# A change to a kernel

A Trainium2 kernel in raw Bass. Each change is traced through the code before it is run; then its result is given, and at the end why.

## The inputs

From the reference program:

~~~python
D_MODEL = 1024
BATCH = 1
SEQ = 512
DEPTH = 1
D_POOL = D_MODEL // 2
POOL_WINDOWS = (2, 4, 8, 16)
N_POOL_GROUPS = len(POOL_WINDOWS)
POOL_GROUP_DIM = D_POOL // N_POOL_GROUPS
V_HEAD_DIM = 64
N_HEADS = (D_MODEL // 2) // V_HEAD_DIM
D_ATTN = N_HEADS * V_HEAD_DIM
D_MIX = D_POOL + D_ATTN
QK_NOPE_DIM = 64
QK_ROPE_DIM = 32
QK_DIM = QK_NOPE_DIM + QK_ROPE_DIM
Q_LORA_RANK = D_MODEL // 4
KV_LORA_RANK = D_MODEL // 8
ROPE_THETA = 10000.0
Q_BLOCK = 128
D_IN_PROJ = D_POOL + Q_LORA_RANK + KV_LORA_RANK + QK_ROPE_DIM
N_EXPERTS = 32
TOP_K = 4
D_EXPERT = D_MODEL
SWIGLU_ALPHA = 1.702
SWIGLU_LIMIT = 7.0
MOE_BLOCK = 128
RMS_EPS = 1e-6
H_A = 4
DK_A = 128
DV_A = 128
W_A = H_A * DV_A
CONV_W = 4
CHUNK = 64
H_B = 4
R_KV = 128
DV_B = 128
W_B = H_B * DV_B
H_IDX = 8
D_IDX = 64
TOPK_MAX = 256
N_BUCKETS = 32
MAX_EXACT = 16
MAX_DIST = 128
EPS = 1e-6
SPLITS = (3 * W_A, W_A, H_A, H_A, H_B * R_KV, R_KV, W_B, H_IDX * D_IDX, D_IDX, H_IDX)
D_IN = 3792
def setup_inputs(seed=0):
    out = dict(first_inputs(seed))
    for name, value in second_inputs(seed + 1).items():
        if name != "x":
            out[name + "_2"] = value
    return out
def setup_inputs(seed=0):
    import zlib
    import numpy as np
    out = dict(_drawn_inputs(seed))
    spreads = {}
    factors = {'b_gate_up': 8.0,
     'b_down': 8.0,
     'b_ada_2': 4.433,
     'g_gdn_2': 14.35,
     'g_kv_2': 8.0,
     'rel_bias_2': 2.917,
     'g_post_2': 3.882}
    for name, (base, spread) in spreads.items():
        noise = np.random.default_rng([zlib.crc32(name.encode()), seed]).standard_normal(out[name].shape)
        drawn = base * np.exp(spread * noise) if base else spread * noise
        out[name] = __import__('jax').numpy.asarray(drawn.astype(out[name].dtype))
    for name, factor in factors.items():
        out[name] = (out[name] * factor).astype(out[name].dtype)
    return out
~~~

## The kernel

This version passes the check below. Parts that the changes do not touch are left out, as marked.

~~~python
import math
from contextlib import ExitStack
import numpy as np
import concourse.bass as bass
from concourse import mybir
P = 128
F32, BF16, F16 = mybir.dt.float32, mybir.dt.bfloat16, mybir.dt.float16
F32R = mybir.dt.float32r
I32, U32 = mybir.dt.int32, mybir.dt.uint32
ALU = mybir.AluOpType
ACT = mybir.ActivationFunctionType
AX = mybir.AxisListType.X
S, D = 512, 1024
T, KT = S // P, D // P
EPS = 1e-6
NEG = -1.0e30
# ... lines 17 to 29 left out
HA, HB, HI, DI = 4, 4, 8, 64
# ... lines 31 to 44 left out
_at = 0
for _name, _n in (("ident", P), ("ones", P), ("upper", P), ("strict", P), ("negmask", P), ("iota", P),
                  ("token", T), ("freq", 1), ("phase", 1), ("sign", 1), ("base0", E), ("iota16", MAX_EXTRA),
                  ("poolinv", 4 * 16)):
# ... lines 49 to 54 stand in the diff
    part, free = p[:, None], p[None, :]
    def put(name, value, n):
        c[:, CON[name]:CON[name] + n] = value
    put("ident", part == free, P)
    put("ones", 1.0, P)
    put("upper", part <= free, P)
    put("strict", part < free, P)
    put("negmask", np.where(free <= part, 0.0, NEG), P)
    put("iota", free, P)
    put("token", part + P * np.arange(T)[None, :], T)
    half = ROPE // 2
    freq = (np.float32(10000.0) ** (-np.arange(half, dtype=np.float32) / np.float32(half))).astype(np.float32)
    put("freq", freq[p % half][:, None], 1)
    put("sign", np.where(p % ROPE < half, -1.0, 1.0)[:, None], 1)
    put("base0", P * np.arange(E)[None, :], E)
# ... lines 70 to 82 stand in the diff
    large = 16 + (np.log(nf / np.float32(16)) / np.float32(math.log(8.0)) * np.float32(16)).astype(np.int32)
    bucket = np.where(n < 16, n, np.minimum(large, BUCKETS - 1))
    onehot = (bucket[None, :] == np.arange(BUCKETS)[:, None]).astype(np.float32)
    return c, levels, onehot
class Place:
# ... lines 88 to 92 left out
    def take(self, *shape, dt=F32, parts=P):
        n = int(np.prod(shape))
        words = n if dt not in (BF16, F16) else (n + 1) // 2
        assert self.at + words <= self.end, (self.at, words, self.end)
        ap = self.base[0:parts, self.at:self.at + words]
        self.at += words
        if dt != F32:
            ap = ap.bitcast(dt)
        if len(shape) == 2:
            ap = ap.rearrange("p (a b) -> p a b", a=shape[0])
        if len(shape) == 3:
            ap = ap.rearrange("p (a b c) -> p a b c", a=shape[0], b=shape[1])
        return ap
RING = CHUNKS * 2048
REST = 28632
PARTS_AT = REST - 2 * (PARTS - EARLY) * 2048
def build(nc, a, out):
    with ExitStack() as ctx:
        sems, stages = {}, []
        def sig(name):
            if name not in sems:
                sems[name] = nc.alloc_semaphore(f"{name}_{len(stages)}")
            return sems[name]
# ... lines 116 to 120 left out
        ring = ctx.enter_context(nc.sbuf_tensor("ring", [P, RING], F32))
        rest = ctx.enter_context(nc.sbuf_tensor("rest", [P, REST], F32))
        base = {"ring": nc.sbuf_base - 4 * (RING + REST), "rest": nc.sbuf_base - 4 * REST}
        def rounded(name, where, at, n):
            return nc.alloc_sbuf_tensor_at(name, [P, n], F32R, offset=base[where] + 4 * at)[:]
# ... lines 126 to 128 left out
        parts = [rounded(f"part{n}", where, at, 2048) for n, (where, at) in enumerate(places)]
        hi = parts[0:EARLY] + parts[2 * EARLY:EARLY + PARTS]
        lo = parts[EARLY:2 * EARLY] + parts[EARLY + PARTS:]
        bank = [ctx.enter_context(nc.psum_tensor(f"bank{n}", [P, 512], F32)) for n in range(8)]
# ... lines 133 to 152 left out
        m["free"] = keep.at
        m["h2_dram"] = nc.dram_tensor("h2_rows", [S, D], F32, kind="Internal").ap()
        m["y_dram"] = nc.dram_tensor("expert_rows", [BLOCKS * P, D], F32, kind="Internal").ap()
        m["bias_dram"] = nc.dram_tensor("bias_by_distance", [HB, S + P], F32, kind="Internal").ap()
# ... lines 157 to 171 left out
    def link(self, ins):
        self.n += 1
        ins.then_inc(self.sem, 1)
        self.eng.wait_ge(self.sem, self.n)
def newton(nc, chain, y, v, tmp):
    chain.link(nc.vector.scalar_tensor_tensor(out=tmp, in0=v, scalar=-0.5, in1=y, op0=ALU.mult, op1=ALU.mult))
    chain.link(nc.vector.tensor_tensor(tmp, tmp, y, ALU.mult))
    return nc.vector.scalar_tensor_tensor(out=y, in0=tmp, scalar=1.5, in1=y, op0=ALU.add, op1=ALU.mult)
def first_block(nc, a, m):
    sig, bank, ring, rest, x = m["sig"], m["bank"], m["ring"], m["rest"], m["x"]
    keep = Place(rest, m["first_free"], REST)
    ident, ones = con(m, "ident", P), con(m, "ones", P)
# ... lines 184 to 208 left out
    var, inv, tmp = keep.take(S), keep.take(S), keep.take(S)
# ... lines 210 to 237 left out
    SCALE = QK ** -0.5
# ... lines 239 to 243 left out
    with nc.Block() as block:
# ... lines 245 to 303 left out
        def _(pool):
# ... lines 305 to 316 left out
            for g in range(GROUPS):
# ... lines 318 to 330 left out
                nc.gpsimd.tensor_tensor(pa, pa, uT[:, g, :], ALU.subtract).then_inc(sig("pool_diff"), 1)
        @block.scalar
        def _(act):
# ... lines 334 to 377 left out
            for i in range(N_ATT):
# ... lines 379 to 381 left out
                nc.scalar.activation(probs[:, i % 2, 0:keys(i)], bank[i % 2][:, 0:keys(i)], ACT.Exp,
                                     bias=rowmax[:, i:i + 1], scale=SCALE,
# ... lines 384 to 417 left out
        def _(pe):
            pe.wait_ge(sig("con_loaded"), 16)
            pe.wait_ge(sig("vec_loaded"), 16 * 13)
            nc.tensor.transpose(bank[7][:, 0:NVEC], vec[0:NVEC, :], ident[0:NVEC, 0:NVEC]).then_inc(sig("vec_turned"), 1)
# ... lines 422 to 492 left out
            def scores(i):
# ... lines 494 to 497 left out
                nc.tensor.matmul(bank[i % 2][:, q0:q0 + P], ident_b, negmask_b, start=False, stop=True, skip_group_check=True).then_inc(sig("scores_ready"), 1)
# ... lines 499 to 520 left out
            for i in range(N_ATT + 2):
# ... lines 522 to 525 left out
                if i - 2 in POOL_TURNS:
                    g = POOL_TURNS.index(i - 2)
                    pe.wait_ge(sig("pool_squared"), g + 1)
                    nc.tensor.matmul(bank[7][:], ones, sq[:, g % 2, :], start=(g == 0), stop=(g == GROUPS - 1), skip_group_check=True).then_inc(sig("pool_summed"), 1)
# ... lines 530 to 588 left out
        def _(dve):
# ... lines 590 to 599 left out
            V.tensor_copy(strict_b, con(m, "strict", P))
# ... lines 601 to 638 left out
            V.scalar_tensor_tensor(out=lat[:, 0, :], in0=lat[:, 0, :], scalar=col(m, "g_kv"), in1=inv, op0=ALU.mult, op1=ALU.mult).then_inc(sig("kv_norm"), 1)
# ... lines 640 to 666 left out
            for i in range(N_ATT + 2):
# ... lines 668 to 678 left out
                if i == POOL_NORM_TURN + 2:
                    root(3, inv, var, tmp)
                    for g in range(GROUPS):
                        V.scalar_tensor_tensor(out=mixT[:, g, :], in0=mixT[:, g, :], scalar=col(m, "g_out_pool", g), in1=inv, op0=ALU.mult, op1=ALU.mult).then_inc(sig("mixT_pool"), 1)
# ... lines 683 to 734 left out
            for c in range(EARLY):
                dve.wait_ge(sig("first_hi"), c + 1)
                V.tensor_tensor(m["lo"][c], ring[:, c * 2048:(c + 1) * 2048], m["hi"][c].bitcast(F32), ALU.subtract).then_inc(sig("first_lo"), 1)
# ... lines 738 to 743 left out
            V.tensor_tensor(m["gates"], best[:, :, 0:TOPK], spread(best[:, :, 0], TOPK), ALU.subtract).then_inc(sig("best_ready"), 1)
# ... lines 745 to 795 left out
def repeat(ap, n):
    return ap.unsqueeze(1).broadcast_to([ap.shape[0], n] + list(ap.shape[1:]))
def load_chunk(sp, a, m, e, c, slot, signal="chunk_loaded"):
# ... lines 799 to 824 left out
        for n, part in enumerate(("_hi", "_lo")):
# ... lines 826 to 833 left out
def experts(nc, a, m):
    sig, bank, ring = m["sig"], m["bank"], m["ring"]
# ... lines 836 to 839 left out
    ident, iota = con(m, "ident", P), con(m, "iota", P)
# ... lines 841 to 855 left out
    def make_lo(eng, e, c):
        eng.wait_ge(sig("hi_ready"), CHUNKS * e + c + 1)
        pool = c in POOL_CHUNKS
        (nc.gpsimd if pool else nc.vector).tensor_tensor(lo[c % PARTS], raw(c), hi[c % PARTS].bitcast(F32), ALU.subtract).then_inc(sig("pool_lo_ready" if pool else "lo_ready"), 1)
    def flat(ap, h):
        return ap[:, 4 * h:4 * h + 4, :].rearrange("p k n -> p (k n)")
    with nc.Block() as block:
# ... lines 863 to 1043 left out
        def _(dve):
# ... lines 1045 to 1068 left out
            def rows_lo(n):
                for h in range(2):
                    dve.wait_ge(sig(f"xT_hi{h}"), n)
                    V.tensor_tensor(flat(xT_lo, h), bank[5 - h][:], flat(xT_hi, h).bitcast(F32), ALU.subtract).then_inc(sig(f"xT_lo{h}"), 1)
            def act_lo(h, n):
                dve.wait_ge(sig(f"actT_hi{h}"), n)
                V.tensor_tensor(flat(actT_lo, h), bank[4 + h][:], flat(actT_hi, h).bitcast(F32), ALU.subtract).then_inc(sig(f"actT_lo{h}"), 1)
# ... lines 1076 to 1102 left out
            V.tensor_tensor(b_rem[0:96, :], b_raw[0:96, :], b_gu[0:96, :], ALU.subtract).then_inc(sig("b_rem0"), 1)
# ... lines 1104 to 1107 left out
            V.tensor_tensor(b_rem[64:96, :], b_rem[64:96, :], b_gu[64:96, :], ALU.subtract).then_inc(sig("b_rem1"), 1)
# ... lines 1109 to 1120 left out
def extra_experts(nc, a, m):
    sig, bank, ring, f = m["sig"], m["bank"], m["ring"], m["f"]
    ident, iota = con(m, "ident", P), con(m, "iota", P)
# ... lines 1124 to 1126 left out
    with nc.Block() as block:
# ... lines 1128 to 1177 left out
        def _(pe):
            n = extra_blocks(pe, m)
            pe.sem_inc(sig("X_down_done"), 1)
            with pe.If(n > 0):
                with pe.Fori(0, n) as j:
# ... lines 1183 to 1189 left out
                    for h in range(2):
                        for k in range(4):
                            ins = nc.tensor.transpose(bank[4 + h][:, k * P:(k + 1) * P], xg[:, (4 * h + k) * P:(4 * h + k + 1) * P], ident)
# ... lines 1193 to 1195 left out
                    for h in range(2):
                        for g in range(2):
                            o = g * DE + h * 512
                            nc.tensor.matmul(bank[2 * h + g][:], m["pick"][0:96, bass.ds(e, 1)].broadcast_to([96, P]), m["b_gu"][0:96, o:o + 512], start=True, stop=False, skip_group_check=True)
                        for c in range(4):
                            w = ring[:, (4 * h + c) * 2048:(4 * h + c + 1) * 2048].rearrange("p (k g n) -> p k g n", k=2, g=2)
                            pe.wait_ge(sig(f"X_chunk_loaded{4 * h + c}"), 32 * j + 32)
                            for k in range(2):
                                for g in range(2):
                                    ins = nc.tensor.matmul(bank[2 * h + g][:], xT[:, 2 * c + k, :], w[:, k, g, :], start=False, stop=(c == 3 and k == 1), skip_group_check=True)
                        ins.then_inc(sig(f"X_gate_up_done{h}"), 1)
                    for h in range(2):
                        pe.wait_ge(sig(f"X_act_ready{h}"), j + 1)
                        for k in range(4):
                            ins = nc.tensor.transpose(bank[4 + h][:, k * P:(k + 1) * P], act_[:, h, k * P:(k + 1) * P], ident)
                        ins.then_inc(sig(f"X_act_turned{h}"), 1)
                    pe.wait_ge(sig("X_index_ready"), j + 1)
                    for c in range(4):
# ... lines 1214 to 1217 left out
                        for k in range(2):
                            for q in range(2):
                                ins = nc.tensor.matmul(bank[6 + q][:], actT[:, 2 * c + k, :], w[:, k, q * 512:(q + 1) * 512],
                                                       start=(c == 0 and k == 0), stop=(c == 3 and k == 1), skip_group_check=True)
# ... lines 1222 to 1244 left out
def second_block(nc, a, m, out):
    sig, bank, ring, rest, x = m["sig"], m["bank"], m["ring"], m["rest"], m["x"]
    ident, ones, upper = con(m, "ident", P), con(m, "ones", P), con(m, "upper", P)
    strict, negmask = con(m, "strict", P), con(m, "negmask", P)
# ... lines 1249 to 1251 left out
    LT, AT, kg, qgT, u_sb, wT = (front.take(T, HA, P) for _ in range(6))
    state = LT[:, 0].rearrange("p h n -> p (h n)").rearrange("p (h n) -> p h n", h=HA)
    v_new = LT[:, 1]
# ... lines 1255 to 1258 left out
    inverse, inverseT = mid.take(T, HA, P), mid.take(T, HA, P)
    mid = Place(ring, 3 * 4096, 4 * 4096)
    mixT = mid.take(KT, S)
    back = Place(ring, 4 * 4096, RING)
# ... lines 1263 to 1277 stand in the diff
    q_bT, oT = over_rows.take(HB, S), over_rows.take(HA, S)
    ikT, ckvT, ckv = keep.take(S), keep.take(S), keep.take(T, P)
    score = [None] + [keep.take((t + 1) * P) for t in range(1, T)]
    relu = keep.take(2, S)
# ... lines 1282 to 1284 left out
    var, inv, tmp = keep.take(S), keep.take(S), keep.take(S)
    bias = keep.take(HB, S)
# ... lines 1287 to 1289 left out
    beta, g, gc, eg, egl, gl, bg, s1, s2, s3 = (keep.take(T, 4) for _ in range(10))
# ... lines 1291 to 1298 left out
    bias_row = rest[0:HB, m["first_free"] + 3200:m["first_free"] + 3200 + S + P]
    bias_sum, logits, probs = relu, taps[:, :, 0:S], square
    SCALE_B = P ** -0.5
    N_B = T * HB
    def heads(b):
# ... lines 1304 to 1309 stand in the diff
    with nc.Block() as block:
        @block.sync
        def _(sp):
# ... lines 1313 to 1320 left out
            for n in range(2, len(GROUPS2)):
                if n >= 3:
                    sp.wait_ge(sig("tile_done"), 4 * (n - 2) + (1 if n > 3 else 0))
                load_columns(sp, a, m, n).then_inc(sig(f"slot_loaded{n % 3}"), 16)
                if n == 2:
# ... lines 1326 to 1331 left out
                    for h in range(HB):
                        src = bass.AP(m["bias_dram"].tensor, h * (S + P), [[1, P], [1, S]])
                        sp.dma_start(bias[:, h, :], src).then_inc(sig("bias_loaded"), 16)
# ... lines 1335 to 1341 stand in the diff
            sp.wait_ge(sig("kv_turned"), T)
            for k in range(KT):
                if k == 6:
                    sp.wait_ge(sig("inverseT_step"), 7 * T)
# ... lines 1346 to 1351 left out
        def _(pool):
# ... lines 1353 to 1367 left out
            for i in range(2):
                for t in range(T):
                    c = slice(t, t + 1)
                    pool.wait_ge(sig(f"squares{i}"), t + 1)
                    chain.link(nc.gpsimd.tensor_scalar(ssv[:, c], (ss, ss2)[i][:, c], 1.0 / D, EPS, ALU.mult, ALU.add))
                    root_of(ssv[:, c], (ssi, sst)[i][:, c]).then_inc(sig(f"root{i}"), 1)
            pool.wait_ge(sig("var_ready"), 1)
# ... lines 1375 to 1398 stand in the diff
                if i >= 2:
                    pool.wait_ge(sig("logits_ready"), i - 1)
                else:
                    pool.wait_ge(sig("bias_turned"), HB)
                    pool.wait_ge(sig("chosen"), 3)
                mask = negmask if t == 0 else score[t]
                nc.gpsimd.tensor_tensor(bias_sum[:, i % 2, 0:n], bias[:, h, 3 * P - t * P:3 * P - t * P + n], mask, ALU.add).then_inc(sig("bias_sum_ready"), 1)
# ... lines 1406 to 1409 left out
        def _(act):
# ... lines 1411 to 1424 left out
            for k in range(KT):
                act.wait_ge(sig("hT_turned"), k + 1)
                A.activation(hT[:, k, :], bank[k % 2][:], ACT.Identity, bias=m["mod_shift"][:, k:k + 1], scale=m["mod_scale"][:, k:k + 1]).then_inc(sig("hT_ready"), 1)
            act.wait_ge(sig("bias_row_done"), 1)
            A.activation(bias_row[:, 0:S], bank[7][0:HB, :], ACT.Copy)
            A.activation(bias_row[:, S:S + P], bank[6][0:HB, 0:P], ACT.Copy).then_inc(sig("bias_row_ready"), 1)
            for n in range(5):
                act.wait_ge(sig("tile_done"), n + 1)
# ... lines 1433 to 1473 left out
            for n in range(12):
                act.wait_ge(sig("tile_done"), 6 + n)
# ... lines 1476 to 1479 left out
                if n >= 1 and n - 1 < 8:
                    rsqrt(n, inv, var)
            for n in range(12):
                i = 17 + n
                act.wait_ge(sig("tile_done"), i + 1)
# ... lines 1485 to 1493 left out
            for h in range(HB):
                act.wait_ge(sig("bias_done"), h + 1)
                A.activation(bias[:, h, :], bank[4 + h % 2][:], ACT.Copy).then_inc(sig("bias_turned"), 1)
            for t in range(T):
                act.wait_ge(sig("diff_ready"), t + 1)
                if t >= 2:
                    act.wait_ge(sig("qg_ready"), t - 1)
                A.activation(decay_row[:, t % 2], bank[0 + 4 * (t % 2)][:].rearrange("p (h n) -> p h n", h=HA), ACT.Exp).then_inc(sig("decay_row_ready"), 1)
                A.activation(diff[:, t % 2], diff[:, t % 2], ACT.Exp).then_inc(sig("decay_ready"), 1)
                A.activation(egl[:, t, :], egl[:, t, :], ACT.Exp).then_inc(sig("egl_ready"), 1)
                if t == 0:
# ... lines 1505 to 1516 stand in the diff
            for i in range(N_B):
                t = i // HB
                n = (t + 1) * P
                if delta_chunk(i, 2) is not None:
                    d = delta_chunk(i, 2)
                    act.wait_ge(sig("o_done"), d + 1)
                    A.activation(oT[:, :, d * P:(d + 1) * P], bank[2][:].rearrange("p (h n) -> p h n", h=HA), ACT.Copy).then_inc(sig("oT_ready"), 1)
# ... lines 1524 to 1526 left out
                A.activation(probs[:, i % 2, 0:n], logits[:, i % 2, 0:n], ACT.Exp, bias=rowmax[:, i:i + 1], accum_out=rowsum[:, i:i + 1]).then_inc(sig("probs_exp"), 1)
                if i >= 1:
                    j = i - 1
                    nj = (j // HB + 1) * P
# ... lines 1531 to 1539 left out
            for h in range(HA):
                A.activation(flat(o_square, h), oT[:, h, :], ACT.Square).then_inc(sig("o_squared"), 1)
            for h in range(HA):
                act.wait_ge(sig("var_ready"), 10 + h)
                A.activation(flat(o_inv, h), flat(o_var, h), ACT.Ln).then_inc(sig("o_logs"), 1)
            for h in range(HA):
# ... lines 1546 to 1553 left out
        def _(pe):
            M = nc.tensor
            for n in range(2 * T):
                M.matmul(bank[n][:], m["gateT"][:, n // 2, :], m["b_down"][:, (n % 2) * 512:(n % 2 + 1) * 512], start=True, stop=True).then_inc(sig("expert_bias_done"), 1)
            for k in range(KT):
                if k >= 2:
                    pe.wait_ge(sig("hT_ready"), k - 1)
                for t in range(T):
                    if k == 0:
                        pe.wait_ge(sig("xn_ready"), t + 1)
                    ins = M.transpose(bank[k % 2][:, t * P:(t + 1) * P], xn[:, t, k * P:(k + 1) * P], ident)
                ins.then_inc(sig("hT_turned"), 1)
            pe.wait_ge(sig("buckets_loaded"), 32)
            M.matmul(bank[7][0:HB, :], rel_bias, bucket_rows[:, 0:S], start=True, stop=True)
            M.matmul(bank[6][0:HB, 0:P], rel_bias, bucket_rows[:, S:S + P], start=True, stop=True).then_inc(sig("bias_row_done"), 1)
            pe.wait_ge(sig("hT_ready"), KT)
            def tile(i, w, c0, n):
                if i >= 2:
                    pe.wait_ge(sig("tile_read"), i - 1)
                for k in range(KT):
                    ins = M.matmul(bank[i % 2][0:n, :], w[:, k, c0:c0 + n], hT[:, k, :], start=(k == 0), stop=(k == KT - 1))
                ins.then_inc(sig("tile_done"), 1)
# ... lines 1576 to 1585 left out
            for t in range(T):
                o = bank[6 + t // 3][:, (t % 3) * 144:(t % 3) * 144 + 144]
                for k in range(KT):
                    ins = M.matmul(o, hT[:, k, t * P:(t + 1) * P], w_small[:, k, DI:208], start=(k == 0), stop=(k == KT - 1), skip_group_check=True)
# ... lines 1590 to 1592 left out
            for i in range(3 * HI):
                t, h = 1 + i // HI, i % HI
                r = slice(64 * (h % 2), 64 * (h % 2) + 64)
                if i >= 2:
                    pe.wait_ge(sig("relu_ready"), i - 1)
                if i == 10:
                    pe.wait_ge(sig("ckv_ready"), 1)
                    for q in range(T):
                        ins = M.transpose(bank[4][:, q * P:(q + 1) * P], ckv[:, q, :], ident)
                    ins.then_inc(sig("ckv_turned"), 1)
                M.matmul(bank[2 + i % 2][:, 0:(t + 1) * P], iqT[r, h // 2, t * P:(t + 1) * P], ikT[r, 0:(t + 1) * P], start=True, stop=True).then_inc(sig("index_done"), 1)
            pe.wait_ge(sig("small_ready"), 1)
            def qk_sum(n):
# ... lines 1606 to 1608 left out
                M.matmul(bank[7][:], ones, square[:, n % 2, :], start=True, stop=True).then_inc(sig("qk_summed"), 1)
# ... lines 1610 to 1616 left out
                    pass
            pe.wait_ge(sig("levels_loaded"), 16)
            pe.wait_ge(sig("bias_loaded"), 64)
            pe.wait_ge(sig("ckvT_ready"), 1)
# ... lines 1621 to 1627 stand in the diff
            ins.then_inc(sig("gc_done"), 1)
            pe.wait_ge(sig("tile_read"), 29)
            pe.wait_ge(sig("qk_normed"), 8)
            pe.wait_ge(sig("relu_ready"), 3 * HI)
            pe.wait_ge(sig("bias_turned"), HB)
            pe.wait_ge(sig("silu_ready"), 12)
            pe.wait_ge(sig("gc_ready"), 1)
            def chunk_products(t):
                b0, b1 = 4 * (t % 2), 4 * (t % 2) + 1
                c = slice(t * P, (t + 1) * P)
                if t >= 1:
                    pe.wait_ge(sig("chunks_ready"), t)
# ... lines 1640 to 1642 left out
                for h in range(HA):
                    o = slice(h * P, (h + 1) * P)
                    M.matmul(bank[b0][:, o], g[:, t, h:h + 1].broadcast_to([P, P]), upper, start=True, stop=True, skip_group_check=True)
                    ins = M.matmul(bank[b1][:, o], beta[:, t, h:h + 1].broadcast_to([P, P]), ident, start=True, stop=True, skip_group_check=True)
                ins.then_inc(sig("rows_done"), 1)
                for h in range(HA):
                    o = slice(h * P, (h + 1) * P)
                    M.matmul(bank[2][:, o], qkvT[:, 4 + h, c], qkvT[:, 4 + h, c], start=True, stop=True, skip_group_check=True)
                    ins = M.matmul(bank[3][:, o], qkvT[:, 4 + h, c], qkvT[:, h, c], start=True, stop=True, skip_group_check=True)
                ins.then_inc(sig("kk_done"), 1)
                for h in range(HA):
                    o = slice(h * P, (h + 1) * P)
                    M.transpose(bank[6][:, o], qkvT[:, 4 + h, c], ident)
                    ins = M.transpose(bank[7][:, o], qkvT[:, 8 + h, c], ident)
                ins.then_inc(sig("kv_turned"), 1)
            for t in range(T):
                chunk_products(t)
# ... lines 1660 to 1679 stand in the diff
                    pe.wait_ge(sig("u_ready"), t - 1)
                    pe.wait_ge(sig("wT_ready"), t - 1)
                for h in range(HA):
                    o = slice(h * P, (h + 1) * P)
                    M.matmul(bank[t % 2][:, o], inverseT[:, t, h, :], u_sb[:, t, h, :], start=True, stop=True, skip_group_check=True)
                    ins = M.matmul(bank[2 + t % 2][:, o], wT[:, t, h, :], inverseT[:, t, h, :], start=True, stop=True, skip_group_check=True)
# ... lines 1686 to 1688 left out
            def b_logits(i):
                t, h = i // HB, i % HB
                if i >= 2:
                    pe.wait_ge(sig("logits_ready"), i - 1)
                M.matmul(bank[3 + i % 2][:, 0:(t + 1) * P], q_bT[:, h, t * P:(t + 1) * P], ckvT[:, 0:(t + 1) * P], start=True, stop=True).then_inc(sig("b_logits_done"), 1)
            def b_turn(i):
# ... lines 1695 to 1697 left out
                for k in range(i // HB + 1):
                    ins = M.transpose(bank[5][:, k * P:(k + 1) * P], probs[:, i % 2, k * P:(k + 1) * P], ident)
                ins.then_inc(sig("probs_turned"), 1)
            def b_weigh(i):
                t, h = i // HB, i % HB
# ... lines 1703 to 1705 left out
                for k in range(t + 1):
                    ins = M.matmul(bank[6 + t % 2][:, h * P:(h + 1) * P], ckv[:, k, :], probsT[:, i % 2, k * P:(k + 1) * P], start=(k == 0), stop=(k == t), skip_group_check=True)
                ins.then_inc(sig("weighed"), 1)
            def delta_before(t):
                if t:
                    pe.wait_ge(sig("state_ready"), t)
                    for h in range(HA):
                        ins = M.matmul(bank[0][:, h * P:(h + 1) * P], wT[:, t, h, :], state[:, h, :], start=True, stop=True, skip_group_check=True)
                    ins.then_inc(sig("ws_done"), 1)
            def delta_outputs(t):
# ... lines 1716 to 1718 left out
                for h in range(HA):
                    o = slice(h * P, (h + 1) * P)
                    if t:
                        M.matmul(bank[2][:, o], state[:, h, :], qgT[:, t, h, :], start=True, stop=False, skip_group_check=True)
                    ins = M.matmul(bank[2][:, o], v_new[:, h, :], AT[:, t, h, :], start=(t == 0), stop=True, skip_group_check=True)
                ins.then_inc(sig("o_done"), 1)
                if t < T - 1:
                    for h in range(HA):
                        ins = M.matmul(bank[1][:, h * P:(h + 1) * P], kg[:, t, h, :], v_new[:, h, :], start=True, stop=True, skip_group_check=True)
# ... lines 1728 to 1739 left out
            for h in range(HA):
                pe.wait_ge(sig("o_squared"), h + 1)
                M.matmul(bank[h][:], ones, flat(o_square, h), start=True, stop=True).then_inc(sig("o_summed"), 1)
            pe.wait_ge(sig("w_uv_loaded"), 16)
            pe.wait_ge(sig("ob_ready"), T)
            for h in range(HB):
# ... lines 1746 to 1749 left out
                M.matmul(bank[4 + h % 2][:], w_uv[:, h, :], mixT[:, 4 + h, :], start=True, stop=True).then_inc(sig("uv_done"), 1)
            def mix(t, c, ks, first, last):
                for k in ks:
                    if t == 0 and c == 0 and k < 4:
                        pe.wait_ge(sig("mixT_a"), k + 1)
                    ins = M.matmul(bank[2 * (t % 2) + c][:], mixT[:, k, t * P:(t + 1) * P], w_out[:, k, c * 512:(c + 1) * 512], start=(first and k == ks[0]), stop=(last and k == ks[-1]), skip_group_check=True)
# ... lines 1756 to 1758 left out
            pe.wait_ge(sig("mixT_b"), HB)
# ... lines 1760 to 1769 left out
        def _(dve):
# ... lines 1771 to 1821 left out
            chain.link(V.tensor_tensor(s1, small[:, :, 12:16], repeat(dt_bias, T), ALU.add))
# ... lines 1823 to 1841 left out
            chain.link(V.tensor_tensor(g, g, repeat(a_log, T), ALU.mult))
            V.tensor_scalar(g, g, -1.0, None, ALU.mult).then_inc(sig("g_ready"), 1)
            GONE = -3.0e38
            def choose(i):
# ... lines 1846 to 1848 left out
                if r == 15:
                    V.tensor_scalar(score[t], score[t], -2.0e38, NEG, ALU.is_gt, ALU.mult).then_inc(sig("chosen"), 1)
# ... lines 1851 to 1854 left out
            def l2_end(n):
                root(n, inv, var, tmp)
                dve.wait_ge(sig("qk_squared"), n + 1)
                V.scalar_tensor_tensor(out=qkvT[:, n, :], in0=qkvT[:, n, :], scalar=(P ** -0.5 if n < 4 else 1.0), in1=inv, op0=ALU.mult, op1=ALU.mult).then_inc(sig("qk_normed"), 1)
# ... lines 1859 to 1879 left out
                    choose(next(rounds))
                dve.wait_ge(sig("z_sigm"), n + 1)
                V.tensor_tensor(dst, dst, square[:, n % 2, :], ALU.mult).then_inc(sig("z_ready"), 1)
# ... lines 1883 to 1908 stand in the diff
                dve.wait_ge(sig("kv_turned"), t + 1)
                dve.wait_ge(sig("egl_ready"), t + 1)
# ... lines 1911 to 1928 stand in the diff
            def delta_values(t):
                dve.wait_ge(sig("u_ready"), T)
                if t == 0:
                    V.tensor_copy(v_new, u_sb[:, 0]).then_inc(sig("v_new_ready"), 1)
                else:
                    dve.wait_ge(sig("ws_done"), t)
                    V.tensor_tensor(v_new, u_sb[:, t], heads(0), ALU.subtract).then_inc(sig("v_new_ready"), 1)
            def delta_state(t):
                dve.wait_ge(sig("gain_done"), t + 1)
                if t == 0:
                    ins = V.tensor_copy(state, heads(1))
                else:
                    dve.wait_ge(sig("state_ready"), t)
                    for h in range(HA):
                        ins = V.scalar_tensor_tensor(out=state[:, h, :], in0=state[:, h, :], scalar=gl[:, t, h:h + 1], in1=bank[1][:, h * P:(h + 1) * P], op0=ALU.mult, op1=ALU.add)
                ins.then_inc(sig("state_ready"), 1)
            for i in range(N_B + 3):
# ... lines 1946 to 1949 left out
                if i < N_B:
                    t = i // HB
# ... lines 1952 to 1960 left out
                if 1 <= i <= N_B:
                    j = i - 1
                    nj = (j // HB + 1) * P
# ... lines 1964 to 1966 left out
                if i >= HB + 2 and (i - 2) % HB == 0:
                    t = (i - 2) // HB - 1
                    dve.wait_ge(sig("weighed"), HB * (t + 1))
                    V.tensor_copy(mixT[:, 4:8, t * P:(t + 1) * P], heads(6 + t % 2)).then_inc(sig("ob_ready"), 1)
            for h in range(HA):
                dve.wait_ge(sig("o_summed"), h + 1)
                variance(flat(o_var, h), bank[h][:], 1.0 / P)
            for h in range(HA):
                V.scalar_tensor_tensor(out=mixT[:, h, :], in0=oT[:, h, :], scalar=col(m, "g_gdn"), in1=z_a[:, h, :], op0=ALU.mult, op1=ALU.mult).then_inc(sig("mixT_gated"), 1)
            for h in range(HB):
                dve.wait_ge(sig("uv_done"), h + 1)
                V.tensor_tensor(mixT[:, 4 + h, :], bank[4 + h % 2][:], z_b[:, h, :], ALU.mult).then_inc(sig("mixT_b"), 1)
            for h in range(HA):
# ... lines 1980 to 1982 left out
            for t in range(T):
                c1 = slice(t, t + 1)
# ... lines 1985 to 1988 left out
                for c in range(2):
                    o = slice(c * 512, (c + 1) * 512)
                    part = (inv, tmp)[c]
                    if t:
                        dve.wait_ge(sig("x_out"), t)
# ... lines 1994 to 2012 stand in the diff
          "conv_w_2", "a_log_2", "dt_bias_2", "g_gdn_2", "g_kv_2", "w_uv_2", "rel_bias_2", "w_out_2", "g_post_2"]
def kernel(**inputs):
    import numpy as _np
# ... lines 2016 to 2020 left out
    table, levels, onehot = constants()
    for name, value in [(n, inputs[n]) for n in INPUTS] + [("constants", table), ("levels", levels), ("buckets", onehot)]:
# ... lines 2023 to 2028 left out
~~~

## The check

Each version is built for the chip and then run in the instruction-level simulator with its race detector on. The run must end, and the outputs must be finite and agree with the reference within bounds. A version can fail by a data race, a semaphore race, a deadlock, NaN or inf, wrong values, a read of memory that it has not written, or a refusal by the build. The simulator fills memory that was never written with NaN and refuses most reads of bytes that still belong to an earlier tile. The race detector takes semaphore waits and drains, with what follows from them, as order. Queue order serves between TensorE's matmuls and transposes, except in the row-tile case below; on another engine it does not order a compute instruction's write after an earlier compute instruction's read, whatever the distance. It also counts as data races, when nothing orders them, two engines on one PSUM bank and 32-partition quadrant, reads included; two matmuls from different row tiles of one tiling mode into one bank and quadrant; and two Pool instructions in which different Q7 cores both read or both write the same 16 partitions, the cores being counted from each operand's start partition. A wait on an engine's compute instruction covers its earlier compute instructions. Most reads of SBUF or PSUM bytes last written under another tensor's name are refused, padding included.

## Change 1, to the kernel above

~~~diff
--- before.py
+++ after.py
@@ -49,6 +49,8 @@
     CON[_name] = _at
     _at += _n
 NCON = _at
+HALF = P // 2
+LEVELS = 7 * HALF + 2 * P
 def constants():
     c = np.zeros((P, NCON), np.float32)
     p = np.arange(P)
@@ -70,13 +72,14 @@
     put("iota16", np.arange(MAX_EXTRA)[None, :], MAX_EXTRA)
     t = np.arange(16)
     put("poolinv", np.concatenate([1.0 / np.minimum(t + 1, w) for w in (2, 4, 8, 16)])[None, :], 64)
-    levels = np.zeros((P, 8 * P), np.float32)
-    levels[:, 7 * P:] = part + free == P - 1
+    levels = np.zeros((P, LEVELS), np.float32)
+    levels[:, 7 * HALF:7 * HALF + P] = part + free == P - 1
+    levels[:, 7 * HALF + P:] = np.where(part <= free, 0.0, NEG)
     for n in range(7):
         b = 1 << n
-        same = part // (2 * b) == free // (2 * b)
-        put_at = same & (part % (2 * b) < b) & (free % (2 * b) >= b)
-        levels[:, n * P:(n + 1) * P] = put_at
+        first = p[p % (2 * b) < b]
+        same = part // (2 * b) == first[None, :] // (2 * b)
+        levels[:, n * HALF:(n + 1) * HALF] = same & (part % (2 * b) >= b)
     dist = (S - 1) - np.arange(S + P)
     n = np.maximum(dist, 0)
     nf = np.maximum(n, 1).astype(np.float32)
@@ -1263,15 +1266,16 @@
     qkvT = back.take(12, S)
     iqT = back.take(4, S)
     back = Place(ring, 4 * 4096 + 12 * S, RING)
-    step_L, cross = back.take(2, HA, P), back.take(2, HA, P)
-    diff, decay_row = step_L, cross
+    diff, decay_row = back.take(2, HA, P), back.take(2, HA, P)
+    cross = diff
     back = Place(ring, 4 * 4096, RING)
     w_out = back.take(KT, D)
     keep = Place(rest, m["first_free"], REST)
     rows = [ring[:, 3 * 4096 + n * D:3 * 4096 + (n + 1) * D] for n in range(12)] + [keep.take(D) for _ in range(4)]
     w_small = keep.take(KT, 208)
     tables = Place(rest, keep.at - KT * 208, keep.at)
-    levels, w_uv = tables.take(8, P), tables.take(HB, P)
+    levels, w_uv = tables.take(LEVELS), tables.take(HB, P)
+    turned_round, upper_min = levels[:, 7 * HALF:7 * HALF + P], levels[:, 7 * HALF + P:LEVELS]
     z_a, z_b = keep.take(HA, S), keep.take(HB, S)
     xn = rest[:, keep.at - 4096:keep.at].rearrange("p (t d) -> p t d", t=T)
     over_rows = Place(rest, m["first_free"], m["first_free"] + 4 * D)
@@ -1304,6 +1308,12 @@
         return bank[b][:].rearrange("p (h n) -> p h n", h=HA)
     def flat(ap, h):
         return ap[:, h].rearrange("p h n -> p (h n)")
+    def firsts(ap, n):
+        return ap.rearrange("p (m two b) -> p m two b", two=2, b=1 << n)[:, :, 0, :]
+    def firsts_of_heads(ap, n):
+        return ap.rearrange("p h (m two b) -> p h m two b", two=2, b=1 << n)[:, :, :, 0, :]
+    def packed(ap, n):
+        return ap.rearrange("p (h m b) -> p h m b", h=HA, b=1 << n)
     def delta_chunk(i, step):
         t, at = divmod(i - 4, 3)
         return t if at == step and 0 <= t < T else None
@@ -1335,7 +1345,7 @@
                 if n == 3:
                     sp.wait_ge(sig("small_done"), 2)
                     sp.wait_ge(sig("tile_done"), 5)
-                    sp.dma_start(levels, a["levels"].rearrange("p (n c) -> p n c", n=8)).then_inc(sig("levels_loaded"), 16)
+                    sp.dma_start(levels, a["levels"]).then_inc(sig("levels_loaded"), 16)
                     sp.dma_start(w_uv, a["w_uv_2"][0].rearrange("h r d -> r h d")).then_inc(sig("w_uv_loaded"), 16)
             sp.wait_ge(sig("chunks_ready"), T)
             sp.wait_ge(sig("qg_ready"), T)
@@ -1375,24 +1385,9 @@
             root_of(ssv, ssi).then_inc(sig("ckv_root"), 1)
             nc.gpsimd.memset(taps[:, 0, 0:3], 0.0)
             nc.gpsimd.memset(taps[:, 1, 0:3], 0.0).then_inc(sig("taps_zero"), 1)
-            for t in range(T):
-                pool.wait_ge(sig("decay_ready"), t + 1)
-                if t >= 1:
-                    pool.wait_ge(sig("chunks_ready"), t)
-                d = diff[:, t % 2]
-                nc.gpsimd.tensor_tensor(inv.rearrange("p (h n) -> p h n", h=HA), d, repeat(strict, HA), ALU.mult).then_inc(sig("strict_ready"), 1)
-                nc.gpsimd.tensor_tensor(tmp.rearrange("p (h n) -> p h n", h=HA), d, repeat(upper, HA), ALU.mult).then_inc(sig("upper_ready"), 1)
-            pool.wait_ge(sig("levels_loaded"), 16)
-            for n in range(7):
-                for t in range(T):
-                    i = n * T + t
-                    if i == 0:
-                        pool.wait_ge(sig("chunks_ready"), T)
-                        pool.wait_ge(sig("upper_ready"), T)
-                        pool.wait_ge(sig("strict_ready"), T)
-                    if i >= 2:
-                        pool.wait_ge(sig("cross_done"), i - 1)
-                    nc.gpsimd.tensor_tensor(step_L[:, i % 2], LT[:, t], repeat(levels[:, n, :], HA), ALU.mult).then_inc(sig("step_ready"), 1)
+            pool.wait_ge(sig("tile_done"), 29)
+            for t in range(T):
+                nc.gpsimd.tensor_copy(inverse[:, t], repeat(ident, HA)).then_inc(sig("inverse_begun"), 1)
             for i in range(N_B):
                 t, h = i // HB, i % HB
                 n = (t + 1) * P
@@ -1505,12 +1500,8 @@
                     act.wait_ge(sig("gc_ready"), 1)
                     A.activation(eg, gc, ACT.Exp).then_inc(sig("eg_ready"), 1)
             for i in range(7 * T):
-                act.wait_ge(sig("cross_done"), i + 1)
-                if i >= 2:
-                    act.wait_ge(sig("joined"), i - 1)
-                else:
-                    act.wait_ge(sig("qg_ready"), T)
-                A.activation(cross[:, i % 2], bank[i % 2][:].rearrange("p (h n) -> p h n", h=HA), ACT.Copy).then_inc(sig("cross_ready"), 1)
+                act.wait_ge(sig("inverse_turned"), i + 1)
+                A.activation(inverseT[:, i % T], heads(4 + i % 2), ACT.Copy).then_inc(sig("inverseT_step"), 1)
             for t in range(T):
                 act.wait_ge(sig("uw_done"), t + 1)
                 A.activation(wT[:, t], bank[2 + t % 2][:].rearrange("p (h n) -> p h n", h=HA), ACT.Copy).then_inc(sig("wT_ready"), 1)
@@ -1621,7 +1612,7 @@
             for h in range(HB):
                 if h >= 2:
                     pe.wait_ge(sig("bias_turned"), h - 1)
-                M.matmul(bank[4 + h % 2][:], levels[:, 7, :], bias[:, h, :], start=True, stop=True).then_inc(sig("bias_done"), 1)
+                M.matmul(bank[4 + h % 2][:], turned_round, bias[:, h, :], start=True, stop=True).then_inc(sig("bias_done"), 1)
             pe.wait_ge(sig("g_ready"), 1)
             for t in range(T):
                 ins = M.matmul(bank[6][:, 4 * t:4 * t + 4], upper, g[:, t, :], start=True, stop=True, skip_group_check=True)
@@ -1660,20 +1651,39 @@
             pe.wait_ge(sig("chunks_ready"), T)
             pe.wait_ge(sig("kv_chunk_ready"), T)
             pe.wait_ge(sig("decay_row_ready"), T)
-            for n in range(7):
-                for t in range(T):
-                    i = n * T + t
-                    if i >= 2:
-                        pe.wait_ge(sig("cross_ready"), i - 1)
-                    pe.wait_ge(sig("step_ready"), i + 1)
-                    if n:
-                        pe.wait_ge(sig("inverse_step"), i - T + 1)
-                    for h in range(HA):
-                        ins = M.matmul(bank[i % 2][:, h * P:(h + 1) * P], step_L[:, i % 2, h, :], ident if n == 0 else inverse[:, t, h, :], start=True, stop=True, skip_group_check=True)
-                    ins.then_inc(sig("cross_done"), 1)
-                    if i >= 1:
-                        join(nc, pe, m, i - 1, cross, inverse, inverseT, ident)
-            join(nc, pe, m, 7 * T - 1, cross, inverse, inverseT, ident)
+            def below(i):
+                n, t = i // T, i % T
+                if i >= 2:
+                    pe.wait_ge(sig("cross_ready"), i - 1)
+                if n:
+                    pe.wait_ge(sig("inverse_step"), i - T + 1)
+                for h in range(HA):
+                    ins = M.matmul(bank[i % 2][:, h * HALF:(h + 1) * HALF], LT[:, t, h, :], firsts(ident if n == 0 else inverse[:, t, h, :], n), start=True, stop=True, skip_group_check=True)
+                ins.then_inc(sig("cross_done"), 1)
+            def join(i):
+                t = i % T
+                pe.wait_ge(sig("cross_ready"), i + 1)
+                pe.wait_ge(sig("inverseT_step"), i - T + 1)
+                if i >= T + 2:
+                    pe.wait_ge(sig("inverse_step"), i - 1)
+                for h in range(HA):
+                    ins = M.matmul(bank[2 + i % 2][:, h * HALF:(h + 1) * HALF], inverseT[:, t, h, :], cross[:, i % 2, h, 0:HALF], start=True, stop=True, skip_group_check=True)
+                ins.then_inc(sig("joined"), 1)
+            def turn_inverse(i):
+                t = i % T
+                pe.wait_ge(sig("inverse_step"), i + 1)
+                if i >= 2:
+                    pe.wait_ge(sig("inverseT_step"), i - 1)
+                for h in range(HA):
+                    ins = M.transpose(bank[4 + i % 2][:, h * P:(h + 1) * P], inverse[:, t, h, :], ident)
+                ins.then_inc(sig("inverse_turned"), 1)
+            for i in range(7 * T + 2):
+                if i < 7 * T:
+                    below(i)
+                if T <= i - 1 < 7 * T:
+                    join(i - 1)
+                if 0 <= i - 2:
+                    turn_inverse(i - 2)
             pe.wait_ge(sig("inverseT_step"), 7 * T)
             for t in range(T):
                 if t >= 2:
@@ -1883,26 +1893,23 @@
             dve.wait_ge(sig("gc_done"), 1)
             V.tensor_copy(gc, bank[6][:, 0:16].rearrange("p (t h) -> p t h", t=T)).then_inc(sig("gc_ready"), 1)
             dve.wait_ge(sig("gc_ready"), 1)
+            dve.wait_ge(sig("levels_loaded"), 16)
             for t in range(T):
                 b0, b1 = 4 * (t % 2), 4 * (t % 2) + 1
                 dve.wait_ge(sig("rows_done"), t + 1)
-                if t >= 2:
-                    dve.wait_ge(sig("strict_ready"), t - 1)
-                    dve.wait_ge(sig("upper_ready"), t - 1)
                 last = bank[b0][:].rearrange("p (h n) -> p h n", h=HA)[:, :, P - 1]
                 V.tensor_tensor(egl[:, t, :], last, gc[:, t, :], ALU.subtract)
                 for h in range(HA):
-                    ins = V.tensor_scalar(diff[:, t % 2, h, :], bank[b0][:, h * P:(h + 1) * P], gc[:, t, h:h + 1], 0.0, ALU.subtract, ALU.min)
+                    ins = V.scalar_tensor_tensor(out=diff[:, t % 2, h, :], in0=bank[b0][:, h * P:(h + 1) * P], scalar=gc[:, t, h:h + 1], in1=upper_min, op0=ALU.subtract, op1=ALU.min)
                 ins.then_inc(sig("diff_ready"), 1)
                 if t == 0:
                     dve.wait_ge(sig("eg_ready"), 1)
                     chain.link(V.tensor_tensor(bg, beta, eg, ALU.mult))
                 dve.wait_ge(sig("kk_done"), t + 1)
-                dve.wait_ge(sig("strict_ready"), t + 1)
-                chain.link(V.tensor_tensor(LT[:, t], heads(2), inv.rearrange("p (h n) -> p h n", h=HA), ALU.mult))
-                chain.link(V.tensor_tensor(LT[:, t], LT[:, t], heads(b1), ALU.mult))
-                dve.wait_ge(sig("upper_ready"), t + 1)
-                V.tensor_tensor(AT[:, t], heads(3), tmp.rearrange("p (h n) -> p h n", h=HA), ALU.mult).then_inc(sig("chunks_ready"), 1)
+                dve.wait_ge(sig("decay_ready"), t + 1)
+                chain.link(V.tensor_tensor(LT[:, t], heads(2), diff[:, t % 2], ALU.mult))
+                V.tensor_tensor(AT[:, t], heads(3), diff[:, t % 2], ALU.mult)
+                V.tensor_tensor(LT[:, t], LT[:, t], heads(b1), ALU.mult).then_inc(sig("chunks_ready"), 1)
                 dve.wait_ge(sig("decay_row_ready"), t + 1)
                 V.tensor_copy(gl[:, t, :], decay_row[:, t % 2, :, P - 1])
                 V.tensor_tensor(qgT[:, t], qkvT[:, 0:4, t * P:(t + 1) * P], decay_row[:, t % 2], ALU.mult).then_inc(sig("qg_ready"), 1)
@@ -1911,18 +1918,32 @@
                 V.tensor_tensor(kg[:, t], heads(6), spread(egl[:, t, :], P), ALU.mult)
                 V.tensor_tensor(u_sb[:, t], heads(7), spread(beta[:, t, :], P), ALU.mult)
                 V.tensor_tensor(wT[:, t], heads(6), spread(bg[:, t, :], P), ALU.mult).then_inc(sig("kv_chunk_ready"), 1)
-            for i in range(7 * T):
+            def mask(i):
+                n = i // T
+                dve.wait_ge(sig("cross_done"), i + 1)
+                if i - 2 >= T:
+                    dve.wait_ge(sig("joined"), i - 2 - T + 1)
+                elif i >= 2:
+                    dve.wait_ge(sig("inverse_step"), i - 1)
+                m_n = repeat(levels[:, n * HALF:(n + 1) * HALF], HA)
+                V.tensor_tensor(cross[:, i % 2, :, 0:HALF], bank[i % 2][:, 0:HA * HALF].rearrange("p (h c) -> p h c", h=HA), m_n, ALU.mult).then_inc(sig("cross_ready"), 1)
+            def step(i):
                 n, t = i // T, i % T
-                one = repeat(ident, HA)
-                dve.wait_ge(sig("joined"), i + 1)
-                prev = one if n == 0 else inverse[:, t]
-                prevT = one if n == 0 else inverseT[:, t]
+                old = firsts_of_heads(inverse[:, t], n)
                 if n:
-                    dve.wait_ge(sig("inverse_step"), i - T + 1)
-                    dve.wait_ge(sig("inverseT_step"), i - T + 1)
-                if n < 6:
-                    V.tensor_tensor(inverse[:, t], prev, heads(2 + i % 2), ALU.subtract).then_inc(sig("inverse_step"), 1)
-                V.tensor_tensor(inverseT[:, t], prevT, heads(4 + i % 2), ALU.subtract).then_inc(sig("inverseT_step"), 1)
+                    dve.wait_ge(sig("joined"), i - T + 1)
+                    change = packed(bank[2 + i % 2][:, 0:HA * HALF], n)
+                else:
+                    dve.wait_ge(sig("inverse_begun"), t + 1)
+                    dve.wait_ge(sig("cross_ready"), i + 1)
+                    change = cross[:, i % 2, :, 0:HALF].rearrange("p h (m b) -> p h m b", b=1 << n)
+                V.tensor_tensor(old, old, change, ALU.subtract).then_inc(sig("inverse_step"), 1)
+            dve.wait_ge(sig("chunks_ready"), T)
+            for i in range(7 * T + 1):
+                if i < 7 * T:
+                    mask(i)
+                if i:
+                    step(i - 1)
             for t in range(T):
                 dve.wait_ge(sig("uw_done"), t + 1)
                 V.tensor_copy(u_sb[:, t], heads(t % 2)).then_inc(sig("u_ready"), 1)
@@ -1994,19 +2015,6 @@
                     chain.link(V.scalar_tensor_tensor(out=part, in0=bank[2 * (t % 2) + c][:], scalar=ssi[:, c1], in1=m["gate_row"][:, o], op0=ALU.mult, op1=ALU.mult))
                     ins = V.tensor_tensor(x[:, t, o], x[:, t, o], part, ALU.add)
                 ins.then_inc(sig("x_out"), 1)
-def join(nc, pe, m, i, cross, inverse, inverseT, ident):
-    sig, bank = m["sig"], m["bank"]
-    n, t = i // T, i % T
-    pe.wait_ge(sig("cross_ready"), i + 1)
-    if i >= 2:
-        pe.wait_ge(sig("inverseT_step"), i - 1)
-    for h in range(HA):
-        o = slice(h * P, (h + 1) * P)
-        turned = ident if n == 0 else inverseT[:, t, h, :]
-        if n < 6:
-            nc.tensor.matmul(bank[2 + i % 2][:, o], turned, cross[:, i % 2, h, :], start=True, stop=True, skip_group_check=True)
-        ins = nc.tensor.matmul(bank[4 + i % 2][:, o], cross[:, i % 2, h, :], turned, start=True, stop=True, skip_group_check=True)
-    ins.then_inc(sig("joined"), 1)
 INPUTS = ["x", "positions", "g_attn_norm", "w_in", "w_pool", "b_pool", "pool_scale", "g_q_a", "w_q_b", "g_kv_a",
           "w_kv_b", "g_out_pool", "g_out_attn", "w_out", "g_ffn_norm", "w_router", "b_router", "w_gate_up",
           "b_gate_up", "w_down", "b_down", "g_final", "c_2", "w_ada_2", "b_ada_2", "g_pre_2", "w_in_2",
~~~

### Trace

1. Hunks in order.
- `HALF` = 64, `LEVELS` = 704.
- `levels` becomes [128, 704]: seven 64-wide masks, the reversal matrix, an upper/NEG mask.
- `diff` and `decay_row` get the two slots, and `cross = diff`. `cross` was the `decay_row` slot before.
- `levels` is taken flat, with views `turned_round` and `upper_min`.
- Helpers `firsts`, `firsts_of_heads`, `packed`.
- Flat `levels` DMA.
- Pool loses the strict/upper/step products and their waits. It gains four copies of `ident` into `inverse`, after `tile_done` 29.
- ScalarE copies bank 4/5 into `inverseT` and raises `inverseT_step`.
- PE uses `turned_round`.
- PE `below` (banks 0/1), `join` (banks 2/3), `turn_inverse` (banks 4/5).
- DVE chunk loop: new `diff`, waits on `decay_ready` and `levels_loaded`.
- DVE `mask` and `step`.
- The old `join` is removed.

2. Space and shapes. `tables` holds 8·208 = 1664 words and now needs 704 + 512 = 1216. `firsts(…, n)` is [128, 64/b, b], which is 64 columns, into `h*HALF` slices. `firsts_of_heads` has three free dims. `mask` and `step` each take one PSUM input. Everything fits.

3. Counts. `cross_done`, `cross_ready`, `inverse_step`, `inverse_turned` and `inverseT_step` each reach 28, and `joined` reaches 24. `inverse_step` now comes only from DVE and `inverseT_step` only from ScalarE. The waits for `inverseT_step` 7·T = 28 are met.

4. Progress. DVE order is mask0, mask1, step0, mask2, step1 and so on. PE trip i runs below(i), join(i−1), turn(i−2).
- below(2) needs `cross_ready` 1, from mask0.
- turn(0) needs step0, which needs `inverse_begun` 1 and `cross_ready` 1.
- below(4) needs `inverse_step` 1 and `cross_ready` 3.
- join(4), on trip 5, needs mask4, which needs below(4), and `inverseT_step` 1, from turn(0).
- mask6 needs `joined` 1, which is join(4), already issued on trip 5.
- turn(4), on trip 6, needs step4. Step4 follows mask5, which needs below(5), and it needs join(4).
- At the end, trip 28 has join(27), trip 29 has turn(27), and step27 needs `joined` 24.
No cycle forms.

5. `cross` slots. Mask(i) overwrites what step(i−2) or join(i−2) read. For i = 2..5 it waits on `inverse_step` i−1, which is step(i−2). For i ≥ 6 it waits on `joined` i−5, which is join(i−2). Mask0 and mask1 overwrite `diff`, last read by the DVE chunk products. `dve.wait_ge(sig("chunks_ready"), T)` orders those, and the `decay_ready` 4 wait orders ScalarE's in-place Exp.

6. Banks in the inverse loop.
- below(i) waits on `cross_ready` i−1, the read of bank i%2 by mask(i−2).
- join(4) and join(5) write banks 2/3 after `chunks_ready` 4. Later joins wait on `inverse_step` i−1.
- turn(i) waits on `inverseT_step` i−1. Turn0 and turn1 write banks 4/5 after `decay_row_ready` 4, `chunks_ready` 4 and `kv_chunk_ready` 4.
- The later u/w matmuls on banks 0–3 wait on `inverseT_step` 28. That chains through turn27 to step27, which follows mask27.

7. `inverse` and `inverseT`.
- step(i), n ≥ 1, rewrites what below(i) and turn(i−4) read. Both precede join(i) on PE, and step waits on join(i).
- Its own read of step(i−4) is covered by below(i)'s `inverse_step` wait.
- ScalarE's copy i overwrites what join(i) read, and turn(i) follows join(i).
- Pool's copy waits on `tile_done` 29, the last projection tile. The lines placing `inverse` in `ring` are left out. Its earlier writer in the passing code ran later, so the placement cannot be checked.

8. Does the new `diff` write race with earlier readers? Trip t ≥ 2 writes `diff[:, t % 2]`. The removed waits were `strict_ready`/`upper_ready` t−1. The readers are now DVE's own `LT` and `AT` products of trip t−2. DVE waits on `rows_done` t+1, and `chunk_products(t)` first waits on `chunks_ready` t. That semaphore is now raised by the last `LT` product of trip t−1, which covers all earlier DVE work. The write is ordered. ScalarE's Exp follows `diff_ready`.

9. Does moving `chunks_ready` expose a bank? It now sits on the instruction that reads b1, after the reads of bank 2 (linked) and bank 3, so PE's rewrite of banks 2/3 on trip t+1 is covered. The `LT` read-after-write has `chain.link` on the first product.

10. Bank b0 is read by DVE (`last`, `diff`) and by ScalarE (`decay_row`). ScalarE reads after `diff_ready` t+1. DVE's next read of that bank, on trip t+2, follows `decay_row_ready` t+1. PE's rewrite follows `chunks_ready` t+1 of DVE trip t+1, which waited on `decay_ready` t+2. The two engines are never on the bank together.

11. Pool's removed waits. `bias_sum` is `relu`, and its first writes keep `bias_turned` 4 and `chosen` 3. `chosen` 3 comes after the score accumulation that reads `relu`. Pool previously arrived later, behind `cross_done`, but those two waits are the ones guarding it. DVE's new read of `levels` has `levels_loaded` 16. The four Pool copies all start at partition 0 on both operands, so each core keeps its own partitions.

12. Do `inv` and `tmp` lose an order? Pool no longer writes them, so their last earlier users are in the l2 stage, long before the final stage.

13. Finite values. `min(row − gc, upper_min)` gives −1e30 for part > free, and Exp of that is 0. Exp of −1e30 is the same input the attention masks already feed it, and the result is finite. Positive differences are clipped to 0 or NEG before Exp.

14. Values. `AT` = kq·exp(diff) is upper with the diagonal, as before. `LT` now keeps its diagonal as well.
- below gives LTᵀ·X, with X = `inverse` columns in first halves. X is block-diagonal at size b, so only rows k in column c's own first half are nonzero.
- The mask keeps rows p in the second half of the same 2b block. There k < p, so the diagonal never contributes, and the result is L21·A⁻¹.
- `first` lists columns in (m, b) order, matching `firsts` and `packed`.
- join gives inverseTᵀ·cross = D⁻¹·L21·A⁻¹, subtracted from the first-half columns. At n = 0, D⁻¹ = I, so `cross` is subtracted directly.
- `inverseT` after turn(24..27) is the full transpose.
- Each below/join matmul has `start=True, stop=True`. The Trainium skill, "PSUM — Partial Sum Buffer", states that such a flag clears bits and not data, so neighbouring heads' results survive.
- Only columns 0:256 of those banks and 0:64 of each `cross` head are read, and all are written.

15. Forecast. No printed line leaves an unordered pair, a cycle or a wrong product. The riskiest new printed access is DVE's rewrite of `diff` over its own earlier reads, closed through `pe.wait_ge(sig("chunks_ready"), t)` and `rows_done`. The remaining doubt is Pool's earlier write of `inverse`, guarded by `tile_done` 29, with its placement lines left out. The version is expected to pass.

Verdict before the run: it passes the check (chance of passing: 77 in 100).

### Result

The version passed the check. It also gave the right result on a Trainium2 chip.

## Why change 1 passed

A near version failed with a data race:

~~~text
RaceCondition: Single-core race (core 0)
WRITE(ring) without proper synchronization with prior op READ(ring) which is DVE instruction #1526, but this WRITE is only synchronized with DVE instructions through #1524.
Prior Instruction I-6344 : DVE TensorTensor wait:S[cross_ready_3]>=1 out=[dt.float32@ring_set+12288:[[24576, 128], [2, 256]]] in=[dt.float32@ring_set+12288:[[24576, 128], [2, 256]], dt.float32@ring_set+22528:[[24576, 128], [128, 4], [1, 64]]] op=AluOpType.subtract  update:S[inverse_step_3]++1
[cut]
~~~

From that version to this one:

~~~diff
--- before.py
+++ after.py
@@ -1924,4 +1924,6 @@
                 if i - 2 >= T:
                     dve.wait_ge(sig("joined"), i - 2 - T + 1)
+                elif i >= 2:
+                    dve.wait_ge(sig("inverse_step"), i - 1)
                 m_n = repeat(levels[:, n * HALF:(n + 1) * HALF], HA)
                 V.tensor_tensor(cross[:, i % 2, :, 0:HALF], bank[i % 2][:, 0:HA * HALF].rearrange("p (h c) -> p h c", h=HA), m_n, ALU.mult).then_inc(sig("cross_ready"), 1)
~~~

The weak place is the two-slot `cross` buffer at level n = 0. There no `join` runs, so DVE's `step` reads `cross[:, i % 2, :, 0:HALF]` itself, and DVE's `mask(i + 2)` rewrites that slot. The order is mask0, mask1, step0, mask2, so the write directly follows the read on one engine. The check's stated rule decides it: outside TensorE, queue order does not order a compute instruction's write after an earlier compute instruction's read.

The message's prior instruction is step0. It is a subtract waiting on `cross_ready` >= 1, writing stride-2 columns (256 of them), reading a [128, 4], [1, 64] view in `ring`, and raising `inverse_step`. The write is cut from the message; the repair adds its wait only in `mask`, and mask2 is the first to rewrite the slot that step0 read. Its other wait, `cross_done` 3, leads through below(2) to `cross_ready` 1, that is mask0, two DVE instructions before step0. That fits #1524 against #1526.

`elif i >= 2: dve.wait_ge(sig("inverse_step"), i - 1)` closes it for i = 2..5; from i = 6 the `joined` wait covers the PE reader. In the earlier kernel ScalarE wrote `cross` and PE read it, guarded by `joined` i − 1 and `qg_ready` T. The Trainium skill, "VectorE: DVE Perf Modes", measures stale same-engine read-after-write only. The near version on a chip: not run.

The trace in hindsight. Step 5 decided it: `inverse_step` i−1 for i = 2..5, `joined` i−5 from i = 6. Step 15 ranked the `diff` rewrite as riskiest; the near version broke at step 5's place instead. The run shows no conclusion false, but two details are wrong. Step 10 names `chunks_ready` t+1 for PE's rewrite of bank b0: that rewrite is in `chunk_products(t + 2)`, which waits on `chunks_ready` t+2, the count that DVE trip t+1 raises, so the order still holds. Step 2 gives `step` one PSUM input, but at n = 0 it reads `cross` and takes none. The pass settles the doubt in steps 7 and 15 over Pool's early `ident` copy into `inverse` behind `tile_done` 29. Resting on left-out lines: step 7 (placement of `inverse`), step 11 (`chosen` 3 following the reads of `relu`), step 12 (last earlier users of `inv` and `tmp`), step 13 (attention masks feeding Exp the same NEG).

To carry over. When a change gives the first level of a pipelined loop a shortcut so that DVE both reads and later rewrites a double-buffered slot, check that for those first trips a wait that covers the read (here one on the reader's own semaphore) or an explicit drain comes before the rewrite, since the check does not take DVE queue order as ordering a compute instruction's write after an earlier compute instruction's read.
